# A change to a kernel

A Trainium2 kernel in Tile. Each change is traced through the code before it is run; then its result is given, and at the end why.

## The inputs

From the reference program:

~~~python
D_MODEL = 1024
BATCH = 1
SEQ = 512
DEPTH = 1
SSM_HEADS = 16
SSM_HEAD_DIM = 64
SSM_WIDTH = SSM_HEADS * SSM_HEAD_DIM
SSM_GROUPS = 2
SSM_STATE = 128
SSM_CONV = 4
SSM_CHUNK = 256
SSM_CONV_WIDTH = SSM_WIDTH + 2 * SSM_GROUPS * SSM_STATE
MLA_HEADS = 8
MLA_Q_RANK = 384
MLA_KV_RANK = 256
MLA_NOPE_DIM = 128
MLA_ROPE_DIM = 64
MLA_V_DIM = 128
MLA_WIDTH = MLA_HEADS * MLA_V_DIM
MIX_WIDTH = SSM_WIDTH + MLA_WIDTH
ATTN_BLOCK = 128
ROPE_THETA = 10000.0
IN_SPLITS = (SSM_WIDTH, SSM_CONV_WIDTH, SSM_HEADS, MLA_Q_RANK, MLA_KV_RANK, MLA_ROPE_DIM)
IN_WIDTH = sum(IN_SPLITS)
PEER_HEADS = 8
PEER_N_KEYS = 128
PEER_N_EXPERTS = PEER_N_KEYS ** 2
PEER_HALF_DIM = 128
PEER_TOPK = 16
PEER_TOKEN_BLOCK = 128
DEEPNORM_ALPHA = (2.0 * DEPTH) ** 0.25
DEEPNORM_BETA = (8.0 * DEPTH) ** -0.25
NORM_EPS = 1e-5
kernel_name = 'hybrid_ssd_mla_peer_block'
~~~

The reference program's inputs, by name, type and shape:

~~~text
x: float32 [1, 512, 1024]
ln_in_g: float32 [1024]
ln_in_b: float32 [1024]
w_in: float32 [1, 1024, 3280]
conv_w: float32 [1, 4, 1536]
conv_b: float32 [1, 1536]
dt_bias: float32 [1, 16]
a_log: float32 [1, 16]
d_skip: float32 [1, 16]
ssm_norm_g: float32 [1, 1024]
q_norm_g: float32 [1, 384]
w_q_b: float32 [1, 384, 1536]
kv_norm_g: float32 [1, 256]
w_kv_b: float32 [1, 256, 2048]
w_out: float32 [1, 2048, 1024]
ln_mix_g: float32 [1, 1024]
ln_mix_b: float32 [1, 1024]
w_query: float32 [1, 1024, 2048]
sub_keys: float32 [1, 8, 2, 128, 128]
u_table: float32 [1, 16384, 1024]
v_table: float32 [1, 16384, 1024]
ln_ffn_g: float32 [1, 1024]
ln_ffn_b: float32 [1, 1024]
~~~

## The kernel

This version passes the check below. Parts that the changes do not touch are left out, as marked.

~~~python
import math
from contextlib import ExitStack
import ml_dtypes
import numpy as np
import concourse.bass as bass
import concourse.tile as tile
from concourse import mybir
from concourse._compat import with_exitstack
F32 = mybir.dt.float32
F32R = mybir.dt.float32r
F16 = mybir.dt.float16
BF16 = mybir.dt.bfloat16
I32 = mybir.dt.int32
U32 = mybir.dt.uint32
AF = mybir.ActivationFunctionType
OP = mybir.AluOpType
AX = mybir.AxisListType
PSUM = bass.MemoryType.PSUM
DRAM = bass.MemoryType.DRAM
S = 512
D = 1024
NB = 4
EPS = 1e-5
ALPHA = 2.0 ** 0.25
NEG = -1.0e30
SCALE = 192.0 ** -0.5
NT = 384
LEAD = 54
T_U = 4.24
T_Q = 6.3
ROWS = 5
ENDU = 15
WV = 0.86
GST = (0, 1, 2, 3)
SCB = 10
GSC = 2.0 ** 14
C_COS, C_SIN, C_PQ, C_END = 0, 512, 1024, 1152
T_TRI, T_DK, T_RK, T_END = 0, 128, 256, 384
P_CW, P_CB, P_LG, P_LB, P_QG, P_KG, P_SG, P_END = 0, 48, 60, 68, 76, 79, 81, 89
@with_exitstack
def tile_block(ctx: ExitStack, tc: tile.TileContext, I, out):
    nc = tc.nc
    ctx.enter_context(tc.manual_schedule())
    V, A, T, G = nc.vector, nc.scalar, nc.tensor, nc.gpsimd
    opened = []
    def pool(name, bufs=1, **kw):
        p = tc.alloc_tile_pool(name=name, bufs=bufs, **kw)
        opened.append(p)
        return p
    def close(*ps):
        for p in ps:
            opened.remove(p)
            p.release()
    def mm3(ps, lh, ll, rh, rl, start, stop):
        T.matmul(ps, lh, rh, start=start, stop=False)
        T.matmul(ps, lh, rl, start=False, stop=False)
        T.matmul(ps, ll, rh, start=False, stop=stop)
    def chain(*gs):
        for g in gs:
            yield from g
    class Stream:
        def __init__(self, p, name, srcs, shape, raw=2, la=1, lo=None, bufs=None):
            self.bufs = bufs or la + 1
            self.held, self.hold = (), None
            self.lo = lo or (lambda n: V)
            self.p, self.name, self.srcs, self.shape, self.rawb, self.la = p, name, srcs, shape, raw, la
            self.raw, self.w, self.nl, self.ns = {}, {}, 0, 0
        def loads(self, m):
            while self.nl < min(m, len(self.srcs)):
                t = self.p.tile(self.shape, F32, name=self.name + "r", bufs=self.rawb)[:, :self.srcs[self.nl].shape[-1]]
                nc.sync.dma_start(t, self.srcs[self.nl])
                self.raw[self.nl] = t
                self.nl += 1
        def splits(self, m):
            while self.ns < min(m, len(self.srcs)):
                n = self.ns
                self.loads(n + 1)
                r = self.raw.pop(n)
                w = r.shape[-1]
                p, x, nb = (self.hold, str(n), 1) if n in self.held else (self.p, "", self.bufs)
                h = p.tile(self.shape, F32R, name=self.name + "h" + x, bufs=nb)[:, :w]
                l = p.tile(self.shape, F32R, name=self.name + "l" + x, bufs=nb)[:, :w]
                A.activation(h, r, AF.Copy)
                self.lo(n).tensor_tensor(l, r, h, op=OP.subtract)
                self.w[n] = (h, l)
                self.ns += 1
                self.loads(n + 1 + self.rawb)
        def get(self, n):
            self.w.pop(n - 1, None)
            self.splits(n + 1 + self.la)
            return self.w[n]
    def rsqrt(p, v, shape, tag):
        a = p.tile(shape, F32, name=tag + "a", bufs=2)
        b = p.tile(shape, F32, name=tag + "b", bufs=2)
        y = p.tile(shape, F32, name=tag + "y", bufs=2)
        V.tensor_scalar(a.bitcast(U32), v.bitcast(U32), 1, None, op0=OP.logical_shift_right)
        V.tensor_scalar(y.bitcast(U32), a.bitcast(U32), -1.0, float(0x5F3759DF), op0=OP.mult, op1=OP.add)
        for _ in range(3):
            V.scalar_tensor_tensor(a, y, -0.5, y, op0=OP.mult, op1=OP.mult)
            V.tensor_tensor(b, a, v, op=OP.mult)
            V.scalar_tensor_tensor(y, b, 1.5, y, op0=OP.add, op1=OP.mult)
        return y
    def norm_chain(p, mv, tag, out):
        v = [p.tile([128, 1], F32, name=tag + n, bufs=2) for n in "vhay"]
# ... lines 105 to 108 left out
        V.tensor_scalar(a.bitcast(U32), ve.bitcast(U32), 1, None, op0=OP.logical_shift_right)
        yield
        V.tensor_scalar(y.bitcast(U32), a.bitcast(U32), -1.0, float(0x5F3759DF), op0=OP.mult, op1=OP.add)
        for _ in range(3):
# ... lines 113 to 118 left out
    def bn(p, t, tag):
        st = p.tile([128, 2, 6], F32, name=tag + "st", bufs=2)
        mv = p.tile([128, 2], F32, name=tag + "mv", bufs=2)
        for i in range(2):
            V.bn_stats(st[:, i], t[:, i * 512:(i + 1) * 512])
            yield
        V.bn_aggr(mv, st.rearrange("p a b -> p (a b)"))
        yield mv
    def norm_stats(p, t, tag):
        for mv in bn(p, t, tag):
            pass
        o = []
        for _ in norm_chain(p, mv, tag, o):
            pass
        return mv, o[0]
    cst = pool("cst")
    cs2 = pool("cs2", side="right")
    C = cs2.tile([128, C_END], F32, name="C")
    PAR = cs2.tile([128, P_END], F32, name="PAR")
    HR = cs2.tile([128, 48], F32, name="HR")
    ident = cst.tile([128, 128], F32, name="ident")
    iotaE = cst.tile([128, 128, 2], F16, name="iotaE")
    iaE = cst.tile([128, 16, 16], F16, name="iaE")
    cosT = C[:, C_COS:C_COS + 512]
    sinT = C[:, C_SIN:C_SIN + 512]
    idb = cs2.tile([128, 128], BF16, name="idb")
    nub = cs2.tile([128, 128], BF16, name="nub")
    def rows(t, i):
        nc.sync.dma_start(t, bass.AP(tensor=I["rows"].tensor, offset=I["rows"].offset + i * D,
                                       ap=[[0, 128], [D, 2], [1, D]]))
    def row1(t, i):
        G.dma_start(t, bass.AP(tensor=I["rows"].tensor, offset=I["rows"].offset + i * D, ap=[[0, 128], [1, D]]))
    dram = pool("dram", space=DRAM)
    xsp = dram.tile([NB, 128, D], F32, name="xsp")
    gsp = dram.tile([NT // 32, 128, 128, 32], F32, name="gsp")
    wst = pool("wst")
    zx = pool("zx")
    zt = zx.tile([128, NB, D], F32, name="zt")
    xs = [zx.tile([128, NB, 512], F32, name=f"xs{e}") for e in range(2)]
    hp = pool("hp")
    HH = hp.tile([128, 8, S], F32R, name="HH")
    HL = hp.tile([128, 8, S], F32R, name="HL")
    wk = pool("wk")
    CT = wk.tile([128, T_END], F32, name="CT")
    tri = CT[:, T_TRI:T_TRI + 128]
    nt4 = wk.tile([128, 4, 128], BF16, name="nt4")
    ones = wk.tile([128, 128], F32, name="ones")
    xres = pool("xres")
    XH = xres.tile([128, NB, D], F32, name="XH")
    psA = pool("psA", bufs=4, space=PSUM)
    psB = pool("psB", bufs=4, space=PSUM)
    pa = lambda: psA.tile([128, 512], F32, name="pa")
    pb = lambda: psB.tile([128, 512], F32, name="pb")
# ... lines 172 to 188 left out
    win = Stream(wst, "wi", items, [128, 1024], raw=3, la=2, lo=lambda n: lo_on[0])
    cnt = [0]
    def item():
        cnt[0] += 1
        return win.get(cnt[0] - 1)
    for b in range(NB):
        nc.sync.dma_start(XH[:, b], I["x"][b * 128:(b + 1) * 128, :])
    nc.sync.dma_start(ident, I["idn"])
    nc.sync.dma_start(PAR, I["fpar"])
    win.loads(2)
    nc.sync.dma_start(CT, I["cst1"])
    nc.sync.dma_start(C, I["cst"])
    nc.sync.dma_start(HR, bass.AP(tensor=I["hrow"].tensor, offset=I["hrow"].offset, ap=[[0, 128], [1, 48]]))
    rows(zt[:, 0:2], 0)
    win.loads(3)
    nc.sync.dma_start(nt4.rearrange("p a b -> p (a b)"), I["cb"][:, 0:512])
    nc.sync.dma_start(nub, I["cb"][:, 512:640])
    nc.sync.dma_start(idb, I["cb"][:, 640:768])
    nc.sync.dma_start(iotaE.rearrange("p a b -> p (a b)"), I["ch"][:, 0:256])
    nc.sync.dma_start(iaE.rearrange("p a b -> p (a b)"), I["ch"][:, 256:512])
    V.memset(ones, 1.0)
    mv4 = lnp.tile([128, NB, 2], F32, name="mv4")
    PS8 = [pb() if k % 2 else pa() for k in range(8)]
    for p in range(2):
        bs = slice(2 * p, 2 * p + 2)
        for b in (2 * p, 2 * p + 1):
            st6 = lnp.tile([128, 2, 6], F32, name="st6", bufs=2)
            for i in range(2):
                V.bn_stats(st6[:, i], XH[:, b, i * 512:(i + 1) * 512])
            V.bn_aggr(mv4[:, b], st6.rearrange("p a b -> p (a b)"))
        ve = lnp.tile([128, 2], F32, name="ve", bufs=2)
        nm = lnp.tile([128, 2], F32, name="nm", bufs=2)
# ... lines 221 to 223 left out
        for j, cs, act in (((0, slice(0, D), 1), (1, slice(0, D), 1)) if p == 0 else
                           ((0, slice(0, D), 0), (1, slice(0, 512), 1), (1, slice(512, D), 0))):
            t = XH[:, 2 * p + j, cs]
            if act:
                A.activation(t, t, AF.Identity, bias=nm[:, j:j + 1], scale=rs[:, j:j + 1])
            else:
                V.tensor_scalar(t, t, rs[:, j:j + 1], nm[:, j:j + 1], op0=OP.mult, op1=OP.add)
        for k in range(8):
            for b in (2 * p, 2 * p + 1):
                T.transpose(PS8[k][:, b * 128:(b + 1) * 128], XH[:, b, k * 128:(k + 1) * 128], ident)
        if p == 0:
            win.splits(1)
    for k in range(8):
        ht = lnp.tile([128, S], F32, name="ht", bufs=3)
        pl, pg = PAR[:, P_LB + k:P_LB + k + 1], PAR[:, P_LG + k:P_LG + k + 1]
        A.activation(ht, PS8[k], AF.Identity, bias=pl, scale=pg)
        if k % 2:
            A.activation(HH[:, k], PS8[k], AF.Identity, bias=pl, scale=pg)
        else:
            V.tensor_copy(HH[:, k], ht)
        V.tensor_tensor(HL[:, k], ht, HH[:, k], op=OP.subtract)
        if k == 1:
            win.splits(2)
    for b in range(NB):
        E = V if b == 3 else G
        E.tensor_tensor(XH[:, b], XH[:, b], zt[:, 0], op=OP.mult)
        E.tensor_tensor(XH[:, b], XH[:, b], zt[:, 1], op=OP.add)
        G.dma_start(xsp[b], XH[:, b])
    close(lnp)
    close(xres)
    lat = pool("lat", side="right")
    ssd = pool("ssd", side="right")
    ssw = pool("ssw", side="right")
    btok = ssd.tile([128, NB, 2, 128], F32, name="btok")
    bcT = ssd.tile([128, 4, S], F32, name="bcT")
    qlh = lat.tile([128, 3, S], F32R, name="qlh")
    qll = lat.tile([128, 3, S], F32R, name="qll")
    kvh = lat.tile([128, 2, S], F32R, name="kvh")
    kvl = lat.tile([128, 2, S], F32R, name="kvl")
    kpe = [lat.tile([128, S], F32R, name=f"kpe{i}") for i in range(2)]
    kd = wk.tile([128, S], F32, name="kd")
    def proj_k(ps, hl, k):
        h, l = (z.rearrange("p (k c) -> p k c", k=8)[:, k] for z in hl)
        mm3(ps, h, l, HH[:, k], HL[:, k], k == 0, k == 7)
# ... lines 268 to 279 left out
        ps = pa()
# ... lines 281 to 283 left out
    cu, co = {}, {}
    def conv_a(i, ps):
        c = i - 1
        u = wk.tile([128, S + 3], F32, name="cu", bufs=2)
        a = wk.tile([128, S], F32, name="ca", bufs=3)
        V.memset(u[:, 0:3], 0.0)
        A.activation(u[:, 3:], ps, AF.Copy)
        w = lambda t: PAR[:, P_CW + c * 4 + t:P_CW + c * 4 + t + 1]
        V.tensor_scalar(a, u[:, 0:S], w(0), PAR[:, P_CB + c:P_CB + c + 1], op0=OP.mult, op1=OP.add)
        for t in range(1, 4):
            V.scalar_tensor_tensor(a, u[:, t:t + S], w(t), a, op0=OP.mult, op1=OP.add)
        cu[i] = a
    def conv_b(i):
        a = cu.pop(i)
        if i <= 4:
            o = bcT[:, i - 1]
        else:
            o = wk.tile([128, S], F32, name="co", bufs=2)
        A.activation(o, a, AF.Silu)
        co[i] = o
    def conv_c(i):
        o = co.pop(i)
        if i in (3, 4):
            return
        ps = pb()
        for c in range(NB):
            T.transpose(ps[:, c * 128:(c + 1) * 128], o[:, c * 128:(c + 1) * 128], ident)
        pv = ps.rearrange("p (c t) -> p c t", c=NB)
        if i <= 2:
            A.activation(btok[:, :, i - 1, :], pv, AF.Copy)
        else:
            A.activation(xs[(i - 5) // 4][:, :, (i - 5) % 4 * 128:((i - 5) % 4 + 1) * 128], pv, AF.Copy)
    dtt = ssw.tile([128, NB, 16], F32, name="dtt")
    nac = ssw.tile([128, NB, 16], F32, name="nac")
    eac = ssw.tile([128, NB, 16], F32, name="eac")
    dec_s = ssw.tile([128, NB, 16], F32, name="decs")
    cdec = ssw.tile([128, NB, 16], F32, name="cdec")
    aa = ssw.tile([128, NB, 16], F32, name="aa")
    ssq = lat.tile([128, NB, 2], F32, name="ssq")
    def dt_prep():
        ps = pb()
        for c in range(NB):
            T.transpose(ps[:, c * 16:(c + 1) * 16], kd[64:80, c * 128:(c + 1) * 128], ident[64:80, 64:80])
        t = [ssw.tile([128, NB, 16], F32, name=f"dp{i}") for i in range(5)]
        nA = ssw.tile([128, 16], F32, name="nA")
# ... lines 329 to 336 left out
        V.tensor_scalar(d, e, 2.0, None, op0=OP.add)
        V.reciprocal(r, d)
        V.tensor_tensor(e, e, r, op=OP.mult)
        V.tensor_tensor(d, e, e, op=OP.mult)
# ... lines 341 to 346 left out
        V.scalar_tensor_tensor(r, r, 2.0, e, op0=OP.mult, op1=OP.mult)
        V.scalar_tensor_tensor(dtt, x, 0.0, r, op0=OP.max, op1=OP.add)
        V.scalar_tensor_tensor(aa, dtt, -1.0, nA[:, None, :].to_broadcast([128, NB, 16]), op0=OP.mult, op1=OP.mult)
        yield
        af = aa.rearrange("p c h -> p (c h)")
        ps = pb()
        T.matmul(ps[:, 0:64], tri, af, start=True, stop=True)
        ps2 = pb()
        T.matmul(ps2[:, 0:64], ones, af, start=True, stop=True)
        f = lambda z: z.rearrange("p c h -> p (c h)")
        V.tensor_scalar(f(nac), ps[:, 0:64], -1.0, None, op0=OP.mult)
        V.tensor_tensor(f(dec_s), ps2[:, 0:64], f(nac), op=OP.add)
        A.activation(f(eac), f(nac), AF.Exp, scale=-1.0)
        A.activation(f(dec_s), f(dec_s), AF.Exp)
        A.activation(f(cdec), ps2[:, 0:64], AF.Exp)
        yield
    prev, SD = {}, {}
    hb = lambda ap: ap.rearrange("p (h q) -> p h q", q=64)
    def ssd_a(c, g):
        sl = slice(c * 128, (c + 1) * 128)
        if g == 0:
            pc = pb()
            for e in range(2):
                T.matmul(pc[:, e * 128:(e + 1) * 128], bcT[:, e, sl], bcT[:, 2 + e, sl], start=True, stop=True)
            cbT = SD["cb"] = ssw.tile([128, 2, 128], F32, name="cbT")
            A.activation(cbT.rearrange("p a b -> p (a b)"), pc[:, :256], AF.Copy)
            SD["de"] = ssw.tile([128, 16, 128], F32, name="de")
        de = SD["de"]
        for q in (2 * g, 2 * g + 1):
            pr = pb()
            T.matmul(pr, idb, nt4.rearrange("p a b -> p (a b)"), start=True, stop=False)
            for h in range(4):
                hh = q * 4 + h
                T.matmul(pr[:, h * 128:(h + 1) * 128], aa[:, c, hh:hh + 1].to_broadcast([128, 128]), tri,
                         start=False, stop=h == 3)
            for h in range(4):
                hh = q * 4 + h
                A.activation(de[:, hh], pr[:, h * 128:(h + 1) * 128], AF.Exp, bias=nac[:, c, hh:hh + 1])
        V.tensor_tensor(de[:, g * 8:(g + 1) * 8], de[:, g * 8:(g + 1) * 8],
                        SD["cb"][:, g:g + 1].to_broadcast([128, 8, 128]), op=OP.mult)
    def ssd_x(c):
        xdt = SD["xdt"] = ssw.tile([128, D], F32, name="xdt")
        sh = [128, 8, 64]
        for g in range(2):
            hs = slice(g * 8, g * 8 + 8)
            V.tensor_tensor(hb(xdt)[:, hs], hb(xs[g][:, c]), dtt[:, c, hs, None].to_broadcast(sh), op=OP.mult)
        if c < NB - 1:
            xdw = SD["xdw"] = ssw.tile([128, D], F32, name="xdw")
            V.tensor_tensor(hb(xdw), hb(xdt), dec_s[:, c, :, None].to_broadcast([128, 16, 64]), op=OP.mult)
        for g in range(2):
            V.tensor_tensor(hb(xs[g][:, c]), hb(xs[g][:, c]),
                            HR[:, 32 + g * 8:40 + g * 8, None].to_broadcast(sh), op=OP.mult)
    def ssd_off(c):
        if c:
            for g in range(2):
                po = pb()
                T.matmul(po, bcT[:, 2 + g, c * 128:(c + 1) * 128], prev[0][:, g * 512:(g + 1) * 512],
                         start=True, stop=True)
                yo = ssw.tile([128, 512], F32, name="yo")
                V.tensor_tensor(hb(yo), hb(po), eac[:, c, g * 8:(g + 1) * 8, None].to_broadcast([128, 8, 64]), op=OP.mult)
                V.tensor_tensor(xs[g][:, c], xs[g][:, c], yo, op=OP.add)
    def ssd_y(c, g):
        y = xs[g][:, c]
        for q in (2 * g, 2 * g + 1):
            pd = pb()
            for h in range(4):
                hh = q * 4 + h
                T.matmul(pd[:, h * 128:(h + 1) * 128], SD["de"][:, hh],
                         SD["xdt"][:, (hh // 2) * 128:(hh // 2 + 1) * 128], start=True, stop=True)
            pv = bass.AP(tensor=pd.tensor, offset=pd.offset, ap=[pd.ap[0], [256, 2], [192, 2], [1, 64]])
            yv = y[:, q % 2 * 256:(q % 2 + 1) * 256].rearrange("p (a b q) -> p a b q", a=2, b=2)
            V.tensor_tensor(yv, yv, pv, op=OP.add)
    def ssd_s(c):
        nxt = ssw.tile([128, D], F32, name="prev", bufs=2)
        if c:
            V.tensor_tensor(hb(nxt), hb(prev[0]), cdec[:, c, :, None].to_broadcast([128, 16, 64]), op=OP.mult)
        for g in range(2):
            pS = pb()
            T.matmul(pS, btok[:, c, g], SD["xdw"][:, g * 512:(g + 1) * 512], start=True, stop=True)
            if c:
                V.tensor_tensor(nxt[:, g * 512:(g + 1) * 512], nxt[:, g * 512:(g + 1) * 512], pS, op=OP.add)
            else:
                A.activation(nxt[:, g * 512:(g + 1) * 512], pS, AF.Copy)
        prev[0] = nxt
    def gate(c, e):
        es = slice(e * 512, (e + 1) * 512)
        V.tensor_tensor(xs[e][:, c], xs[e][:, c], zt[:, c, es], op=OP.mult)
        t = wk.tile([128, S], F32, name="co", bufs=2) if e == 0 else ml.tile([128, S], F32, name="rp")
        A.activation(t, xs[e][:, c], AF.Square, accum_out=ssq[:, c, e:e + 1])
    def gate2():
        v = lat.tile([128, NB], F32, name="gv")
        V.tensor_tensor(v, ssq[:, :, 0], ssq[:, :, 1], op=OP.add)
        V.tensor_scalar(v, v, 1.0 / 1024, EPS, op0=OP.mult, op1=OP.add)
        rs = rsqrt(lat, v, [128, NB], "rq")
        for c in range(NB):
            A.activation(xs[1][:, c], xs[1][:, c], AF.Copy, scale=rs[:, c:c + 1])
            V.tensor_scalar(xs[0][:, c], xs[0][:, c], rs[:, c:c + 1], None, op0=OP.mult)
    def y_tr(k):
        e, ks = k // 4, slice(k % 4 * 128, (k % 4 + 1) * 128)
        ps = psT.tile([128, 512], F32, name="pt")
        for c in range(NB):
            T.transpose(ps[:, c * 128:(c + 1) * 128], xs[e][:, c, ks], ident)
        if k == 4:
            XL[1] = zx.tile([128, NB, 512], F32R, name="xs0")
        g = PAR[:, P_SG + k:P_SG + k + 1]
        pv = ps.rearrange("p (c t) -> p c t", c=NB)
        h = ZH[:, :, k * 128:(k + 1) * 128]
        A.activation(h, pv, AF.Copy, scale=g)
        V.scalar_tensor_tensor(XL[e][:, :, ks], pv, g, h, op0=OP.mult, op1=OP.subtract)
    def rope(pool_, px, prot, tag, bufs):
        a = pool_.tile([128, S], F32, name=tag, bufs=bufs)
        V.tensor_tensor(a, px, cosT, op=OP.mult)
        V.tensor_tensor(prot, prot, sinT, op=OP.mult)
        V.tensor_tensor(a, a, prot, op=OP.add)
        return a
    def k_rope():
        p1, p2 = pb(), pb()
        T.matmul(p1, CT[0:64, T_DK:T_DK + 128], kd[0:64], start=True, stop=True)
        T.matmul(p2, CT[0:64, T_RK:T_RK + 128], kd[0:64], start=True, stop=True)
        kr = rope(wk, p1, p2, "co", 2)
        A.activation(kpe[0], kr, AF.Copy)
        V.tensor_tensor(kpe[1], kr, kpe[0], op=OP.subtract)
    dp = dt_prep()
    for i in range(13):
        ps = proj(i)
        if i == 0:
            A.activation(kd[0:80], ps[0:80], AF.Copy)
        else:
            conv_a(i, ps)
        if i >= 2:
            conv_b(i - 1)
        if i >= 3:
            conv_c(i - 2)
        if i in (2, 4, 6, 7, 9):
            next(dp)
        if i == 3:
            k_rope()
        if i == 12:
            ssd_a(0, 0)
    conv_b(12)
    conv_c(11)
    ssd_a(0, 1)
    work = {0: [(conv_c, 12), (ssd_x, 0)], 1: [(ssd_y, 0, 0), (ssd_y, 0, 1)],
            2: [(ssd_s, 0), (ssd_a, 1, 0)], 3: [(ssd_a, 1, 1), (ssd_x, 1), (ssd_off, 1)],
            4: [(ssd_y, 1, 0), (ssd_y, 1, 1)], 5: [(ssd_s, 1), (ssd_a, 2, 0)],
            6: [(ssd_a, 2, 1), (ssd_x, 2), (ssd_off, 2)], 7: [(ssd_y, 2, 0), (ssd_y, 2, 1)],
            8: [(ssd_s, 2), (ssd_a, 3, 0)], 9: [(ssd_a, 3, 1), (ssd_x, 3), (ssd_off, 3)],
            10: [(ssd_y, 3, 0), (gate, 0, 0)], 11: [(ssd_y, 3, 1), (gate, 1, 0), (gate, 2, 0)],
            12: [(gate, 3, 0)]}
    def do(n):
        for f, *a in work[n]:
            f(*a)
    qraw = {}
    sqs, lrs = {}, {}
    def lat_a(i):
        m, g0 = (3, 13) if i == 15 else (2, 16)
        ps = pb()
        for b in range(NB):
            for j in range(m):
                T.matmul(ps[:, b:b + 1], sqs[g0 + j][:, b * 128:(b + 1) * 128], ones[:, 0:1], start=j == 0, stop=j == m - 1)
        v = lat.tile([128, NB], F32, name="lv", bufs=2)
        V.tensor_scalar(v, ps[:, 0:NB], 1.0 / (128 * m), EPS, op0=OP.mult, op1=OP.add)
        rs = rsqrt(lat, v, [128, NB], "ls")
        dg = wk.tile([128, S], F32, name="co", bufs=2)
        for b in range(NB):
            V.tensor_scalar(dg[:, b * 128:(b + 1) * 128], ident, rs[:, b:b + 1], None, op0=OP.mult)
        lrs[i] = dg
    def lat_b(i):
        ps = pb()
        T.matmul(ps, ones, lrs[i], start=True, stop=True)
        lo, hi, g0, oh, ol = (0, 3, P_QG, qlh, qll) if i == 15 else (3, 5, P_KG, kvh, kvl)
        for m in range(lo, hi):
            V.scalar_tensor_tensor(qraw[m], qraw[m], PAR[:, g0 + m - lo:g0 + m - lo + 1], ps,
                                   op0=OP.mult, op1=OP.mult)
            A.activation(oh[:, m - lo], qraw[m], AF.Copy)
            V.tensor_tensor(ol[:, m - lo], qraw[m], oh[:, m - lo], op=OP.subtract)
    for i in range(13, 18):
        ps = proj(i)
        if i == 16:
            lat_a(15)
        q = qraw[i - 13] = wk.tile([128, S], F32, name="qr", bufs=5)
        A.activation(q, ps, AF.Copy)
        sqs[i] = wk.tile([128, S], F32, name="ca", bufs=3)
        A.activation(sqs[i], ps, AF.Square)
        do(i - 13)
        if i == 17:
            lat_b(15)
    for n in range(8):
        hf, kp = divmod(n, 4)
        if kp == 0:
            acc = [pa() for _ in range(4)]
        h, l = item()
        for kk in range(2):
# ... lines 540 to 559 left out
    XL = [mix.tile([128, NB, 512], F32R, name="xl"), None]
    MH = mix.tile([128, 8, S], F32R, name="MH")
    ML = mix.tile([128, 8, S], F32R, name="ML")
    def mixk(k, b):
        if k < 8:
            return ZH[:, b, k * 128:(k + 1) * 128], XL[k // 4][:, b, k % 4 * 128:(k % 4 + 1) * 128]
        return MH[:, k - 8, b * 128:(b + 1) * 128], ML[:, k - 8, b * 128:(b + 1) * 128]
# ... lines 567 to 569 left out
    pu = lambda: psU.tile([128, 512], F32, name="pu")
    ml = pool("ml", side="right")
    pp = pu
    pt3 = [ml.tile([128, 256], F32R, name=f"pt3{j}") for j in range(2)]
    for j in range(2):
        V.memset(pt3[j][:, 0:128].bitcast(F32), 0.0)
    vv, QN, KN, QP, PT, MO = {}, {}, {}, {}, {}, {}
    def evac(ps, h, l):
        A.activation(h, ps, AF.Copy)
        V.tensor_tensor(l, ps, h, op=OP.subtract)
    def pair(nm, w=S, bufs=2):
        return (ml.tile([128, w], F32R, name=nm + "h", bufs=bufs), ml.tile([128, w], F32R, name=nm + "l", bufs=bufs))
    def q_pe(p):
        wh, wl = item()
        ps = pp()
        for k in range(3):
            ks = slice(k * 128, k * 128 + 128)
            mm3(ps, wh[:, ks], wl[:, ks], qlh[:, k], qll[:, k], k == 0, k == 2)
        qx = ml.tile([128, S], F32, name="qx")
        A.activation(qx, ps, AF.Copy)
        yield
        pr = pp()
        T.matmul(pr, C[:, C_PQ:C_PQ + 128], qx, start=True, stop=True)
        a = rope(ml, qx, pr, "rp", 1)
        QP[p] = pair("qp")
        evac(a, *QP[p])
    def v_proj(p):
        wh, wl = item()
        vh = ml.tile([128, NB, 256], F32R, name="vh", bufs=2)
        vl = ml.tile([128, NB, 256], F32R, name="vl", bufs=2)
        vv[p] = (vh, vl)
        for b2 in range(2):
            ps = pp()
            for e in range(2):
                b = b2 * 2 + e
                bs = slice(b * 128, (b + 1) * 128)
                for k in range(2):
                    ks = slice(k * 256, k * 256 + 256)
                    mm3(ps[:, e * 256:(e + 1) * 256], kvh[:, k, bs], kvl[:, k, bs], wh[:, ks], wl[:, ks],
                        k == 0, k == 1)
            evac(ps, vh[:, b2 * 2:b2 * 2 + 2].rearrange("p a b -> p (a b)"),
                 vl[:, b2 * 2:b2 * 2 + 2].rearrange("p a b -> p (a b)"))
            yield
    def qk_nope(h):
        wh, wl = item()
        ps = pp()
        for k in range(3):
            ks = slice(k * 128, k * 128 + 128)
            mm3(ps, wh[:, ks], wl[:, ks], qlh[:, k], qll[:, k], k == 0, k == 2)
        QN[h] = pair("qn")
        evac(ps, *QN[h])
        yield
        ps = pp()
        for k in range(2):
            ks = slice(384 + k * 128, 512 + k * 128)
            mm3(ps, wh[:, ks], wl[:, ks], kvh[:, k], kvl[:, k], k == 0, k == 1)
        KN[h] = pair("kn")
        evac(ps, *KN[h])
        yield
    def scores(h, qb):
        es = slice(h % 2 * 64, h % 2 * 64 + 64)
        n = max(256, 128 * (qb + 1))
        qs = slice(qb * 128, (qb + 1) * 128)
        ps = psT.tile([128, 512], F32, name="pt")
        q, k, qp = QN[h], KN[h], QP[h // 2]
        mm3(ps[:, :n], q[0][:, qs], q[1][:, qs], k[0][:, :n], k[1][:, :n], True, False)
        mm3(ps[:, :n], qp[0][es, qs], qp[1][es, qs], kpe[0][es, :n], kpe[1][es, :n], False, False)
        T.matmul(ps[:, qs], idb, nub, start=False, stop=True)
        n = 128 * (qb + 1)
        mx = ml.tile([128, 1], F32, name="mx", bufs=4)
        V.tensor_reduce(mx, ps[:, :n], axis=AX.X, op=OP.max)
        V.tensor_scalar(mx, mx, -SCALE, None, op0=OP.mult)
        PT[h, qb] = (ps[:, :n], mx)
    def p_exp(h, qb):
        ps, mx = PT[h, qb]
        n = 128 * (qb + 1)
        P = ml.tile([128, n], F32, name=f"P{qb}", bufs=2)
        sm = ml.tile([128, 1], F32, name="sm", bufs=4)
        A.activation(P[:, :n], ps, AF.Exp, bias=mx, scale=SCALE, accum_out=sm)
        PT[h, qb] = (P, sm)
    def p_scale(h, qb):
        P, sm = PT[h, qb]
        n = 128 * (qb + 1)
        V.reciprocal(sm, sm)
        V.tensor_scalar(P[:, :n], P[:, :n], sm, None, op0=OP.mult)
        PT[h, qb] = P
    TT = {}
    def p_tr(h, kb):
        ps = psT.tile([128, 512], F32, name="pt")
# ... lines 659 to 669 left out
    def p_v(h, kb):
        vh, vl = vv[h // 2]
        hs = slice((h % 2) * 128, (h % 2) * 128 + 128)
        if kb == 0:
            MO[h] = psO.tile([128, 512], F32, name="po")
        th, tl, q0 = TT.pop((h, kb))
        mm3(MO[h][:, q0:], vh[:, kb, hs], vl[:, kb, hs], th, tl, kb == 0, kb == 3)
        if kb == 3:
            evac(MO.pop(h), MH[:, h], ML[:, h])
    def w_out_mm(acc, b, k, hl):
        for e in range(2):
            cs = slice(e * 512, (e + 1) * 512)
            mm3(acc[b, e], *mixk(k, b), hl[0][:, cs], hl[1][:, cs], k == 0, k == 15)
    def w_out_step(acc, bl, k):
        hl = item()
        for b in bl:
            w_out_mm(acc, b, k, hl)
    gq, gk = q_pe(0), qk_nope(0)
    for g in (gq, gk, gq, gk, gk):
        next(g, None)
    g = chain(qk_nope(1), v_proj(0))
    next(g)
    acc3 = {}
    for st in range(38):
        h, q = divmod(st, 4)
        if q == 0 and h:
            g = iter(())
            if h < 7:
                g = chain(qk_nope(h + 1), v_proj(h // 2)) if h % 2 == 0 else chain(q_pe(h // 2 + 1), qk_nope(h + 1))
        if 0 < st < 33:
            p_scale((st - 1) // 4, (st - 1) % 4)
# ... lines 701 to 715 left out
        if st == GST[3] + 1:
            gate2()
            ZH = zx.tile([128, NB, D], F32R, name="zt")
# ... lines 719 to 727 left out
    px = lambda: psX.tile([128, 512], F32, name="px")
    pw = lambda: psW.tile([128, 512], F32, name="pw")
    xt = pool("xt", side="right")
    XTH = xt.tile([128, 8, S], F32R, name="XTH")
    XTL = xt.tile([128, 8, S], F32R, name="XTL")
    lnq = pool("lnq", side="right")
    ROW = lnq.tile([128, 2, D], F32, name="ROW")
# ... lines 735 to 737 left out
    win.held = range(cnt[0] + 10, cnt[0] + 14)
    def load_h(b):
        hres[b] = lnq.tile([128, D], F32, name="hres", bufs=3)
        nc.sync.dma_start(hres[b], xsp[b])
    def ln_mix(b, acc):
        t = lnq.tile([128, D], F32, name="xm", bufs=3)
        for e in range(2):
            cs = slice(e * 512, (e + 1) * 512)
            V.scalar_tensor_tensor(t[:, cs], hres[b][:, cs], ALPHA, acc[b, e], op0=OP.mult, op1=OP.add)
        mv, rs = norm_stats(lnq, t, "lm")
        V.scalar_tensor_tensor(t, t, mv[:, 0:1], ROW[:, 0], op0=OP.subtract, op1=OP.mult)
        V.scalar_tensor_tensor(t, t, rs, ROW[:, 1], op0=OP.mult, op1=OP.add)
        nc.sync.dma_start(xsp[b], t)
        return t
    def xt_block(b, t):
        bs = slice(b * 128, (b + 1) * 128)
        for e in range(2):
            ps = px()
            for k in range(4):
                T.transpose(ps[:, k * 128:(k + 1) * 128], t[:, (e * 4 + k) * 128:(e * 4 + k + 1) * 128], ident)
            pv_ = ps.rearrange("p (k c) -> p k c", k=4)
            oh, ol = XTH[:, e * 4:e * 4 + 4, bs], XTL[:, e * 4:e * 4 + 4, bs]
            A.activation(oh, pv_, AF.Copy)
            V.tensor_tensor(ol, pv_, oh, op=OP.subtract)
    sc, scb, qT = {}, {}, {}
    def w_query_fm(m):
        if m < 16:
# ... lines 765 to 770 left out
            qT[m] = rq.tile([128, S], F32, name="qT", bufs=2)
            A.activation(qT[m], ps, AF.Copy)
        if m > 0:
            m -= 1
            q = qT.pop(m)
            for b in range(NB):
# ... lines 777 to 780 left out
                if m % 4 == 3:
                    t = rq.tile([128, 4, 128], F32, name="sc", bufs=SCB)
# ... lines 783 to 785 left out
    TV, TI, TS, PO = {}, {}, {}, {}
    def top16(src, w, val, idx, gs):
# ... lines 788 to 792 left out
        for g in gs:
            t2[g] = rt.tile([128, 128], F32, name="t2", bufs=4)[:, :w]
# ... lines 795 to 800 left out
    IJG = {}
    def stage1(b, q):
        if q == 0:
            TV[b] = rt.tile([128, 16, 16], F32, name="tv", bufs=4)
            TI[b] = rt.tile([128, 16, 16], U32, name="ti", bufs=4)
# ... lines 806 to 808 left out
        cand = rt.tile([128, 2, 88], F32, name="cand", bufs=3)
# ... lines 810 to 815 left out
    def stage2():
        f4 = lambda z: z.rearrange("p b h k -> p (b h k)")
        g4 = lambda z: z.rearrange("p b h k -> p (b h) k")
        d = rt2.tile([128, NB, 8, 16], F32, name="dd")
        sm = rt2.tile([128, NB * 8], F32, name="smm")
        V.tensor_tensor(g4(d), g4(TS4), g4(TS4)[:, :, 0:1].to_broadcast([128, NB * 8, 16]), op=OP.subtract)
        sm_ = lambda n, dt=F32: rt2.tile([128, NB * 128], dt, name=n)
        p3, p2, pf, a1, af, b1 = sm_("p3", U32), sm_("p2", U32), sm_("pf"), sm_("a1"), sm_("af"), sm_("b1")
        abf = rt2.tile([128, NB, 2, 128], F16, name="abf")
        ti = rt2.tile([128, NB, 2, 8, 16, 2], F16, name="tif")
# ... lines 826 to 828 left out
        V.tensor_scalar(p3, pos, 3, None, op0=OP.logical_shift_right)
        V.tensor_scalar(p2, pos, 2, None, op0=OP.logical_shift_right)
# ... lines 831 to 834 left out
        V.tensor_scalar(a1, af, 8.0, 8.0, op0=OP.mult, op1=OP.add)
        V.tensor_scalar(b1, af, 4.0, 24.0, op0=OP.mult, op1=OP.add)
        yield 1.7
        V.tensor_copy(ab(0), v4(af))
        V.tensor_tensor(a1, a1, b1, op=OP.min)
        V.tensor_scalar(b1, af, 0.0, 8.0, op0=OP.is_equal, op1=OP.mult)
        V.tensor_tensor(pf, pf, a1, op=OP.subtract)
        V.tensor_tensor(ab(1), v4(pf), v4(b1), op=OP.add)
# ... lines 843 to 849 left out
        V.tensor_reduce(sm, g4(d), axis=AX.X, op=OP.add)
        V.reciprocal(sm, sm)
        for b in range(NB):
            IJG[b] = ijp.tile([128, 3, 8, 16], F32, name="ijg", bufs=4)
# ... lines 854 to 856 left out
        for b in range(NB):
            eq = rt2.tile([128, 16, 16, 16], F16, name="eq")
# ... lines 859 to 871 left out
    GT = {}
    def g_head(b):
        ijg = IJG.pop(b)
        ps = px()
        for e in range(3):
            T.transpose(ps[:, e * 128:(e + 1) * 128], ijg[:, e].rearrange("p h k -> p (h k)"), ident)
        ijT = ijp.tile([128, 2, 128], F16, name="ijT", bufs=2)
        gT = ijp.tile([128, 2, 128], F16, name="gT", bufs=2)
        A.activation(ijT.rearrange("p a b -> p (a b)"), ps[:, 0:256], AF.Copy)
        A.activation(gT[:, 0], ps[:, 256:384], AF.Copy, scale=GSC)
        V.scalar_tensor_tensor(gT[:, 1], ps[:, 256:384], GSC, gT[:, 0], op0=OP.mult, op1=OP.subtract)
        GT[b] = ijT, gT
    def build_g():
        bc = [128, 4, 128, 2]
        def hot(n):
# ... lines 887 to 889 left out
            oj = gb.tile(bc, F16, name="oj", bufs=2)
            oi = gb.tile(bc, F16, name="oi", bufs=2)
            g1 = gb.tile(bc, F16, name="g1", bufs=2)
# ... lines 893 to 900 left out
        for n in range(48):
# ... lines 902 to 905 left out
            if g % 4 == 0:
                stg = gb.tile([128, 128, 32], F32, name="stg", bufs=2)
# ... lines 908 to 923 left out
    def pump(g, us):
        bal[0] = min(bal[0] + us, us)
        while bal[0] > 0:
            c = next(g, None)
            if c is None:
                bal[0] = 0.0
                return False
            bal[0] -= c
        return True
# ... lines 933 to 937 left out
    win.la = 1
# ... lines 939 to 950 left out
    win.la = 2
# ... lines 952 to 956 left out
    ACT = {}
    def u_chunk(c, psum=None):
        h, l = item()
        h = h.rearrange("p (k j) -> p k j", k=8)
        l = l.rearrange("p (k j) -> p k j", k=8)
        ps = (psum or pu)()[:, :NT]
        for k in range(8):
            mm3(ps, h[:, k], l[:, k], XTH[:, k, :NT], XTL[:, k, :NT], k == 0, k == 7)
        ACT[c] = ap_.tile([128, NT], F32, name="act", bufs=LEAD)
        A.activation(ACT[c], ps, AF.Gelu)
# ... lines 967 to 973 left out
    TS4 = rt.tile([128, NB, 8, 16], F32, name="ts")
    PO4 = rt.tile([128, NB, 8, 16], U32, name="po")
    rq = pool("rq")
    SK = rq.tile([128, 16, 128], F32, name="SK")
    nc.sync.dma_start(SK.rearrange("p a b -> p (a b)"), I["skT"])
    tm = [0.0, 0.0]
    def step_u():
        un[0] += 1
        u_chunk(un[0] - 1)
        tm[0] += T_U
        if lo_on[0] is V:
            tm[1] += 1.2
    un = [uc]
    def drive(fill):
        while True:
            if tm[0] <= tm[1] and un[0] < LEAD:
                step_u()
                continue
            c = next(fill, None)
            if c is None:
                return
            tm[1] += c
# ... lines 996 to 1025 left out
    va = [[psV.tile([128, 512], F32, name=f"va{b}{e}") for e in range(2)] for b in range(3)]
    vst = pool("vst")
    gt = {}
    def load_g(q):
        if q < 32 and q not in gt:
            gt[q] = vst.tile([128, NT // 32, 4, 32], F32, name="gt", bufs=2)
            nc.sync.dma_start(gt[q], gsp[:, :, q * 4:(q + 1) * 4, :].rearrange("b j i t -> j b i t"))
    PP = {}
    pend = []
    def v_prep(c):
        load_g(c // 4)
        if c % 4 == 0:
            load_g(c // 4 + 1)
        a = ACT.pop(c)
        P = vst.tile([128, NT], F32, name="P", bufs=2)
        V.tensor_tensor(P.rearrange("p (b t) -> p b t", t=32), a.rearrange("p (b t) -> p b t", t=32),
                        gt[c // 4][:, :, c % 4, :], op=OP.mult)
        if c % 4 == 3:
            gt.pop(c // 4)
        return P
    def v_hi(c, P):
        Ph = vst.tile([128, NT], F32R, name="Ph", bufs=3)
        A.activation(Ph, P, AF.Copy)
        pend.append((c, P, Ph))
    def v_lo():
        if pend:
            c, P, Ph = pend.pop()
            Pl = vst.tile([128, NT], F32R, name="Pl", bufs=3)
            V.tensor_tensor(Pl, P, Ph, op=OP.subtract)
            PP[c] = (Ph, Pl)
    def v_mm(b, c, hl, es=(0, 1)):
        Ph, Pl = PP[c]
        h, l = hl
        bs = slice(b * 128, (b + 1) * 128)
        for e in es:
            cs = slice(e * 512, (e + 1) * 512)
            T.matmul(va[b][e], Ph[:, bs], h[:, cs], start=c == 0, stop=False)
            T.matmul(va[b][e], Ph[:, bs], l[:, cs], start=False, stop=False)
        for e in es:
            cs = slice(e * 512, (e + 1) * 512)
            T.matmul(va[b][e], Pl[:, bs], h[:, cs], start=False, stop=c == 127)
    def v_chunk(c):
        v_lo()
        P = v_prep(c + 2)
        hl = item()
        v_hi(c + 2, P)
        for b in range(3):
            v_mm(b, c, hl)
    GS = [-1, 0]
    def gather():
        ijg = IJG.pop(3)
        ix = gp_.tile([128, 128], I32, name="ix")
        f = lambda z: z.rearrange("p h k -> p (h k)")
        V.scalar_tensor_tensor(ix, f(ijg[:, 0]), 128.0, f(ijg[:, 1]), op0=OP.mult, op1=OP.add)
        g3 = gp_.tile([128, 128], F32, name="g3")
# ... lines 1081 to 1084 left out
        x3 = gp2.tile([128, D], F32, name="x3")
        nc.sync.dma_start(x3, xsp[3])
        hd = gp2.tile([128, 128], F32, name="hd")
        ac = gp2.tile([128, D], F32, name="ac")
        V.memset(ac, 0.0)
        R = {}
        yield 0.1
        def fetch(s):
            if s < 256:
                R[s] = gp2.tile([128, D], F32, name="row", bufs=ROWS)
                G.indirect_dma_start(out=R[s], out_offset=None, in_=I["u"] if s < 128 else I["v"],
                                     in_offset=bass.IndirectOffsetOnAxis(ap=ix[:, s % 128:s % 128 + 1], axis=0))
# ... lines 1097 to 1113 left out
        R2 = [gp2.tile([128, D], F32, name="row", bufs=ROWS) for _ in range(2)]
# ... lines 1115 to 1117 left out
        V.scalar_tensor_tensor(ac, x3, ALPHA, ac, op0=OP.mult, op1=OP.add)
# ... lines 1119 to 1123 left out
        V.scalar_tensor_tensor(ac, ac, rs, R2[1], op0=OP.mult, op1=OP.add)
# ... lines 1125 to 1136 left out
    while vc < 125:
# ... lines 1138 to 1146 left out
        else:
# ... lines 1148 to 1153 left out
            if not more and fin is None:
                fin = pool("fin", side="right")
                R2 = fin.tile([128, 2, D], F32, name="R2")
                for i in range(2):
                    row1(R2[:, i], 4 + i)
                xr = [fin.tile([128, D], F32, name=f"xr{b}") for b in range(3)]
# ... lines 1160 to 1164 left out
    P = v_prep(127)
# ... lines 1166 to 1168 left out
    def ln_out(b):
        t = xr[b]
        st = fin.tile([128, 2, 6], F32, name="fst", bufs=2)
        mv = fin.tile([128, 2], F32, name="fmv", bufs=2)
# ... lines 1173 to 1182 left out
        for i, _ in enumerate(ch):
# ... lines 1184 to 1189 left out
        if b < 2:
            nm = fin.tile([128, 1], F32, name="nm", bufs=2)
# ... lines 1192 to 1209 left out
    L = [ln_out(b) for b in range(3)]
# ... lines 1211 to 1213 left out
        for _ in g:
# ... lines 1215 to 1217 left out
def _host(inp):
# ... lines 1219 to 1243 left out
    cb = np.zeros((128, 768), ml_dtypes.bfloat16)
    cb[:, 0:512] = np.tile(np.where(le, 0, NEG), 4)
# ... lines 1246 to 1259 left out
    c[:, C_COS:C_COS + 512] = np.tile(np.cos(ang).T.astype(f), (4, 1))
    c[:, C_SIN:C_SIN + 512] = np.tile(np.concatenate([-np.sin(ang).T, np.sin(ang).T]).astype(f), (2, 1))
# ... lines 1262 to 1282 left out
def kernel(**inputs):
    import concourse.bacc as bacc
    from concourse.bass_utils import run_bass_kernel_spmd
    arrays = _host(inputs)
    nc = bacc.Bacc("TRN2", target_bir_lowering=False, num_devices=1)
    ins = {k: nc.dram_tensor(k, v.shape, mybir.dt.from_np(v.dtype), kind="ExternalInput").ap() for k, v in arrays.items()}
    out = nc.dram_tensor("out_0_dram", (S, D), F32, kind="ExternalOutput").ap()
    with tile.TileContext(nc) as tc:
        tile_block(tc, ins, out)
    r = run_bass_kernel_spmd(nc, [arrays], core_ids=[0])
    return r.results[0]["out_0_dram"].reshape(1, S, D)
~~~

## The check

Each version is built for the chip and then run in the instruction-level simulator with its race detector on. The run must end, and the outputs must be finite and agree with the reference within bounds. A version can fail by a data race, a semaphore race, a deadlock, NaN or inf, wrong values, a read of memory that it has not written, or a refusal by the build. The simulator fills memory that was never written with NaN and refuses most reads of bytes that still belong to an earlier tile. Tile gives a tile its slot at its first write; tiles of one tag take their slots in the order in which the code first writes them, while other ready work may be reordered; a deadlock over slots is found when the kernel is built.

## Change 1, to the kernel above

~~~diff
--- before.py
+++ after.py
@@ -151,6 +151,7 @@
     dram = pool("dram", space=DRAM)
     xsp = dram.tile([NB, 128, D], F32, name="xsp")
     gsp = dram.tile([NT // 32, 128, 128, 32], F32, name="gsp")
+    acd = dram.tile([64, 128], F32, name="acd")
     wst = pool("wst")
     zx = pool("zx")
     zt = zx.tile([128, NB, D], F32, name="zt")
@@ -161,7 +162,7 @@
     wk = pool("wk")
     CT = wk.tile([128, T_END], F32, name="CT")
     tri = CT[:, T_TRI:T_TRI + 128]
-    nt4 = wk.tile([128, 4, 128], BF16, name="nt4")
+    ntm = wk.tile([128, 128], BF16, name="ntm")
     ones = wk.tile([128, 128], F32, name="ones")
     xres = pool("xres")
     XH = xres.tile([128, NB, D], F32, name="XH")
@@ -199,16 +200,15 @@
     nc.sync.dma_start(CT, I["cst1"])
     nc.sync.dma_start(C, I["cst"])
     nc.sync.dma_start(HR, bass.AP(tensor=I["hrow"].tensor, offset=I["hrow"].offset, ap=[[0, 128], [1, 48]]))
-    rows(zt[:, 0:2], 0)
     win.loads(3)
-    nc.sync.dma_start(nt4.rearrange("p a b -> p (a b)"), I["cb"][:, 0:512])
+    nc.sync.dma_start(ntm, I["cb"][:, 0:128])
     nc.sync.dma_start(nub, I["cb"][:, 512:640])
     nc.sync.dma_start(idb, I["cb"][:, 640:768])
     nc.sync.dma_start(iotaE.rearrange("p a b -> p (a b)"), I["ch"][:, 0:256])
     nc.sync.dma_start(iaE.rearrange("p a b -> p (a b)"), I["ch"][:, 256:512])
     V.memset(ones, 1.0)
     mv4 = lnp.tile([128, NB, 2], F32, name="mv4")
-    PS8 = [pb() if k % 2 else pa() for k in range(8)]
+    PS8 = [pa() if k < 4 else pb() for k in range(8)]
     for p in range(2):
         bs = slice(2 * p, 2 * p + 2)
         for b in (2 * p, 2 * p + 1):
@@ -231,8 +231,7 @@
         for k in range(8):
             for b in (2 * p, 2 * p + 1):
                 T.transpose(PS8[k][:, b * 128:(b + 1) * 128], XH[:, b, k * 128:(k + 1) * 128], ident)
-        if p == 0:
-            win.splits(1)
+    win.splits(1)
     for k in range(8):
         ht = lnp.tile([128, S], F32, name="ht", bufs=3)
         pl, pg = PAR[:, P_LB + k:P_LB + k + 1], PAR[:, P_LG + k:P_LG + k + 1]
@@ -242,12 +241,13 @@
         else:
             V.tensor_copy(HH[:, k], ht)
         V.tensor_tensor(HL[:, k], ht, HH[:, k], op=OP.subtract)
-        if k == 1:
+        if k == 0:
             win.splits(2)
+            rows(zt[:, 0:2], 0)
+    win.splits(3)
     for b in range(NB):
-        E = V if b == 3 else G
-        E.tensor_tensor(XH[:, b], XH[:, b], zt[:, 0], op=OP.mult)
-        E.tensor_tensor(XH[:, b], XH[:, b], zt[:, 1], op=OP.add)
+        V.tensor_tensor(XH[:, b], XH[:, b], zt[:, 0], op=OP.mult)
+        V.tensor_tensor(XH[:, b], XH[:, b], zt[:, 1], op=OP.add)
         G.dma_start(xsp[b], XH[:, b])
     close(lnp)
     close(xres)
@@ -313,6 +313,12 @@
             A.activation(btok[:, :, i - 1, :], pv, AF.Copy)
         else:
             A.activation(xs[(i - 5) // 4][:, :, (i - 5) % 4 * 128:((i - 5) % 4 + 1) * 128], pv, AF.Copy)
+    de_ = {}
+    def decay_rows(n):
+        if n < 8:
+            t = de_[n] = ssw.tile([128, 8, 128], F32, name="de", bufs=4)
+            G.dma_start(t.rearrange("p h l -> p (h l)"),
+                        acd[n * 8:(n + 1) * 8].rearrange("h l -> (h l)")[None, :].to_broadcast([128, 1024]))
     dtt = ssw.tile([128, NB, 16], F32, name="dtt")
     nac = ssw.tile([128, NB, 16], F32, name="nac")
     eac = ssw.tile([128, NB, 16], F32, name="eac")
@@ -350,6 +356,13 @@
         yield
         af = aa.rearrange("p c h -> p (c h)")
         ps = pb()
+        T.matmul(ps[0:64, 0:128], af, tri, start=True, stop=True)
+        acT = ssw.tile([64, 128], F32, name="acT")
+        A.activation(acT, ps[0:64, 0:128], AF.Copy)
+        G.dma_start(acd, acT)
+        for n in range(4):
+            decay_rows(n)
+        ps = pb()
         T.matmul(ps[:, 0:64], tri, af, start=True, stop=True)
         ps2 = pb()
         T.matmul(ps2[:, 0:64], ones, af, start=True, stop=True)
@@ -370,20 +383,14 @@
                 T.matmul(pc[:, e * 128:(e + 1) * 128], bcT[:, e, sl], bcT[:, 2 + e, sl], start=True, stop=True)
             cbT = SD["cb"] = ssw.tile([128, 2, 128], F32, name="cbT")
             A.activation(cbT.rearrange("p a b -> p (a b)"), pc[:, :256], AF.Copy)
-            SD["de"] = ssw.tile([128, 16, 128], F32, name="de")
-        de = SD["de"]
-        for q in (2 * g, 2 * g + 1):
-            pr = pb()
-            T.matmul(pr, idb, nt4.rearrange("p a b -> p (a b)"), start=True, stop=False)
-            for h in range(4):
-                hh = q * 4 + h
-                T.matmul(pr[:, h * 128:(h + 1) * 128], aa[:, c, hh:hh + 1].to_broadcast([128, 128]), tri,
-                         start=False, stop=h == 3)
-            for h in range(4):
-                hh = q * 4 + h
-                A.activation(de[:, hh], pr[:, h * 128:(h + 1) * 128], AF.Exp, bias=nac[:, c, hh:hh + 1])
-        V.tensor_tensor(de[:, g * 8:(g + 1) * 8], de[:, g * 8:(g + 1) * 8],
-                        SD["cb"][:, g:g + 1].to_broadcast([128, 8, 128]), op=OP.mult)
+        de = de_[c * 2 + g]
+        for h in range(8):
+            hh = g * 8 + h
+            A.activation(de[:, h], de[:, h], AF.Exp, bias=nac[:, c, hh:hh + 1])
+        V.tensor_tensor(de, de, SD["cb"][:, g:g + 1].to_broadcast([128, 8, 128]), op=OP.mult)
+    def ssd_m(c, g):
+        de = de_[c * 2 + g]
+        V.tensor_tensor(de, de, ntm[:, None, :].to_broadcast([128, 8, 128]), op=OP.add)
     def ssd_x(c):
         xdt = SD["xdt"] = ssw.tile([128, D], F32, name="xdt")
         sh = [128, 8, 64]
@@ -411,11 +418,13 @@
             pd = pb()
             for h in range(4):
                 hh = q * 4 + h
-                T.matmul(pd[:, h * 128:(h + 1) * 128], SD["de"][:, hh],
+                T.matmul(pd[:, h * 128:(h + 1) * 128], de_[c * 2 + g][:, hh % 8],
                          SD["xdt"][:, (hh // 2) * 128:(hh // 2 + 1) * 128], start=True, stop=True)
             pv = bass.AP(tensor=pd.tensor, offset=pd.offset, ap=[pd.ap[0], [256, 2], [192, 2], [1, 64]])
             yv = y[:, q % 2 * 256:(q % 2 + 1) * 256].rearrange("p (a b q) -> p a b q", a=2, b=2)
             V.tensor_tensor(yv, yv, pv, op=OP.add)
+        del de_[c * 2 + g]
+        decay_rows(c * 2 + g + 4)
     def ssd_s(c):
         nxt = ssw.tile([128, D], F32, name="prev", bufs=2)
         if c:
@@ -475,22 +484,28 @@
             conv_a(i, ps)
         if i >= 2:
             conv_b(i - 1)
-        if i >= 3:
+        if i >= 5:
             conv_c(i - 2)
+        if i in (4, 5):
+            conv_c(i - 3)
         if i in (2, 4, 6, 7, 9):
             next(dp)
         if i == 3:
             k_rope()
+        if i == 11:
+            ssd_m(0, 0)
         if i == 12:
+            ssd_m(0, 1)
             ssd_a(0, 0)
     conv_b(12)
     conv_c(11)
     ssd_a(0, 1)
-    work = {0: [(conv_c, 12), (ssd_x, 0)], 1: [(ssd_y, 0, 0), (ssd_y, 0, 1)],
-            2: [(ssd_s, 0), (ssd_a, 1, 0)], 3: [(ssd_a, 1, 1), (ssd_x, 1), (ssd_off, 1)],
-            4: [(ssd_y, 1, 0), (ssd_y, 1, 1)], 5: [(ssd_s, 1), (ssd_a, 2, 0)],
-            6: [(ssd_a, 2, 1), (ssd_x, 2), (ssd_off, 2)], 7: [(ssd_y, 2, 0), (ssd_y, 2, 1)],
-            8: [(ssd_s, 2), (ssd_a, 3, 0)], 9: [(ssd_a, 3, 1), (ssd_x, 3), (ssd_off, 3)],
+    work = {0: [(conv_c, 12), (ssd_x, 0), (ssd_m, 1, 0)],
+            1: [(ssd_y, 0, 0), (ssd_y, 0, 1), (ssd_a, 1, 0), (ssd_m, 1, 1)],
+            2: [(ssd_s, 0), (ssd_a, 1, 1), (ssd_m, 2, 0)], 3: [(ssd_x, 1), (ssd_off, 1), (ssd_m, 2, 1)],
+            4: [(ssd_y, 1, 0), (ssd_y, 1, 1), (ssd_a, 2, 0)], 5: [(ssd_s, 1), (ssd_a, 2, 1), (ssd_m, 3, 0)],
+            6: [(ssd_x, 2), (ssd_off, 2), (ssd_m, 3, 1)], 7: [(ssd_y, 2, 0), (ssd_y, 2, 1), (ssd_a, 3, 0)],
+            8: [(ssd_s, 2), (ssd_a, 3, 1)], 9: [(ssd_x, 3), (ssd_off, 3)],
             10: [(ssd_y, 3, 0), (gate, 0, 0)], 11: [(ssd_y, 3, 1), (gate, 1, 0), (gate, 2, 0)],
             12: [(gate, 3, 0)]}
     def do(n):
@@ -499,11 +514,10 @@
     qraw = {}
     sqs, lrs = {}, {}
     def lat_a(i):
-        m, g0 = (3, 13) if i == 15 else (2, 16)
+        m = 3 if i == 15 else 2
         ps = pb()
         for b in range(NB):
-            for j in range(m):
-                T.matmul(ps[:, b:b + 1], sqs[g0 + j][:, b * 128:(b + 1) * 128], ones[:, 0:1], start=j == 0, stop=j == m - 1)
+            T.matmul(ps[:, b:b + 1], sqs[i][:, b * 128:(b + 1) * 128], ones[:, 0:1], start=True, stop=True)
         v = lat.tile([128, NB], F32, name="lv", bufs=2)
         V.tensor_scalar(v, ps[:, 0:NB], 1.0 / (128 * m), EPS, op0=OP.mult, op1=OP.add)
         rs = rsqrt(lat, v, [128, NB], "ls")
@@ -528,6 +542,8 @@
         A.activation(q, ps, AF.Copy)
         sqs[i] = wk.tile([128, S], F32, name="ca", bufs=3)
         A.activation(sqs[i], ps, AF.Square)
+        if i not in (13, 16):
+            V.tensor_tensor(sqs[i], sqs[i], sqs[i - 1], op=OP.add)
         do(i - 13)
         if i == 17:
             lat_b(15)
@@ -591,8 +607,14 @@
         pr = pp()
         T.matmul(pr, C[:, C_PQ:C_PQ + 128], qx, start=True, stop=True)
         a = rope(ml, qx, pr, "rp", 1)
-        QP[p] = pair("qp")
-        evac(a, *QP[p])
+        q2 = [ml.tile([128, S], F32R, name=f"q2{e}", bufs=2) for e in range(2)]
+        ql = ml.tile([128, S], F32R, name="ql")
+        for e in range(2):
+            es = slice(e * 64, e * 64 + 64)
+            A.activation(q2[e][es], a[es], AF.Copy)
+            V.tensor_tensor(ql[es], a[es], q2[e][es], op=OP.subtract)
+            G.dma_start(q2[e][64 - e * 64:128 - e * 64], ql[es])
+            QP[2 * p + e] = q2[e]
     def v_proj(p):
         wh, wl = item()
         vh = ml.tile([128, NB, 256], F32R, name="vh", bufs=2)
@@ -627,13 +649,13 @@
         evac(ps, *KN[h])
         yield
     def scores(h, qb):
-        es = slice(h % 2 * 64, h % 2 * 64 + 64)
         n = max(256, 128 * (qb + 1))
         qs = slice(qb * 128, (qb + 1) * 128)
         ps = psT.tile([128, 512], F32, name="pt")
-        q, k, qp = QN[h], KN[h], QP[h // 2]
+        q, k, q2 = QN[h], KN[h], QP[h]
         mm3(ps[:, :n], q[0][:, qs], q[1][:, qs], k[0][:, :n], k[1][:, :n], True, False)
-        mm3(ps[:, :n], qp[0][es, qs], qp[1][es, qs], kpe[0][es, :n], kpe[1][es, :n], False, False)
+        for kp in kpe:
+            T.matmul(ps[:, :n], q2[:, qs], kp[:, :n], start=False, stop=False)
         T.matmul(ps[:, qs], idb, nub, start=False, stop=True)
         n = 128 * (qb + 1)
         mx = ml.tile([128, 1], F32, name="mx", bufs=4)
@@ -688,7 +710,8 @@
     for g in (gq, gk, gq, gk, gk):
         next(g, None)
     g = chain(qk_nope(1), v_proj(0))
-    next(g)
+    for _ in range(2):
+        next(g)
     acc3 = {}
     for st in range(38):
         h, q = divmod(st, 4)
~~~

### Trace

1. The diff in order.
 - `acd`: new DRAM tile [64,128] F32.
 - `nt4` (1024 B per partition) becomes `ntm` (256 B) in `wk`.
 - `rows(zt[:, 0:2], 0)` moves behind k == 0, and the `PS8` banks are dealt in another order.
 - `win.splits(1)`, `(2)`, `(3)` move or are added. The residual pass on `XH` runs on V for every b.
 - `decay_rows`: tag `de` in `ssw`, [128,8,128] F32 with bufs=4, loaded from `acd` by G.
 - `dt_prep`: one more `pb()`, `acT` [64,128], a store, four loads.
 - `ssd_a` loses its matmuls; `ssd_m` adds the mask; `ssd_y` reads `de_` and refills it.
 - `conv_c` order and the `work` table change.
 - `lat_a` uses pre-summed squares.
 - `q_pe` builds `q2` and `ql` in `ml`; `scores` uses two matmuls for rope.
 - Two `next(g)` before the loop instead of one.

2. `PS8`: four `pa()` and four `pb()` still fill eight distinct banks. Each transpose has its own columns, and the readers index `PS8[k]`. Closed.

3. Is `zt[:, 0:2]` written before it is read? `rows` is called in trip k = 0. The first reader is `V.tensor_tensor(XH[:, b], XH[:, b], zt[:, 0], ...)`, after the k loop. Tile orders the DMA and the read. V takes over from G on SBUF operands, which is legal.

4. Stream: `win` has `la=2`, so 3 slots each for h and l. `splits(3)` completes items 0, 1, 2, filling three slots. Raw tiles are popped as they are split, before their slots are reused. Closed.

5. Decay values. `af` is [128,64] with column c*16+h. `T.matmul(ps[0:64, 0:128], af, tri, ...)` gives row c*16+h, column l, equal to the sum over k of `aa[k,c,h]*tri[k,l]`. The removed matmul had the same sum in every row s. `decay_rows(n)` takes rows 8n to 8n+7. For n = 2c+g that is c*16+g*8, the eight heads that `hh = g * 8 + h` names. n = 0 gives rows 0-7, n = 5 gives 40-47 (c = 2, g = 1), n = 7 gives 56-63. Store and loads are on G, and the Trainium skill says one queue does not order a DMA read after a write. `acd` is a Tile tile, so its dependency produces a semaphore wait. Closed.

6. Mask. `cb[:, 0:512]` is one 128-column pattern tiled four times, so `cb[:, 0:128]` is the full mask. Order per (c,g): m(0,0) at i=11; m(0,1) then a(0,0) at 12; a(0,1). m(1,0) in work 0, a(1,0) in 1; m(1,1) in 1, a(1,1) in 2; m(2,0) in 2, m(2,1) in 3, a(2,0) in 4, a(2,1) in 5; m(3,0) in 5, m(3,1) in 6, a(3,0) in 7, a(3,1) in 8. The mask always precedes Exp. The last `next(dp)` is at i=9, before `de_[0]` is needed. Parts of `dt_prep` are left out, but `aa` and `nac` were needed at i=12 and come from the same final segment.

7. Slots of `de`: n = 0-3 fill four. `ssd_y(0,0)` in work 1 asks for n = 4, after its own matmuls read n = 0. n = 5 follows `ssd_y(0,1)`. n = 6, 7 follow `ssd_y(1,*)` in work 4, ahead of m(3,0) in 5. From n = 8 on the call does nothing. No cycle. `cbT` has one slot: a(1,0) writes it after a(0,1) read it. Closed.

8. `conv_c`: i=4 calls 1; i=5 calls 3 (returns after the pop) and 2; i=6 calls 4. `conv_b` produced each earlier, and 1 to 4 live in `bcT`, not in `co` slots.

9. `lat_a`: `sqs[14] += sqs[13]`, `sqs[15] += sqs[14]`, `sqs[17] += sqs[16]`. The column sums equal the old accumulations. Tag `ca` has 3 slots; `sqs[16]` takes the oldest after its reader. Closed.

10. Rope: `q2[0]` has high parts in 0:64 and low parts in 64:128; `q2[1]` is mirrored. `kpe` holds the key on both halves by `T_DK`, as the old `es` slice needed. Two matmuls give all four products. The F32R DMA is issued from G, the side that may cast. Both halves are written before the read. `QP[h]` exists for both heads of the pair.

11. Space, since `ssw` grows. `de` goes from 16*128*4 = 8192 B to 4*4096 = 16384 B, plus `acT` 512 B, less 768 B in `wk`: net +7936 B. Do both stacks still fit while projections 13-17 run? Left side:
 - `cst` 512+512+512 = 1536
 - `wst` 9 slots of 4096 = 36864
 - `zx` 16384+16384 = 32768
 - `hp` 32768
 - `wk`: CT 1536, ntm 256, ones 512, kd 2048, cu 2*2060 = 4120, ca 6144, co 4096, qr 10240 = 28952
 
 Left total 132888.

12. Right side:
 - `cs2` 4608+356+192+256+256 = 5668
 - `lat`: 24576 of latents and `kpe`, plus 32 for `ssq`, 128 for `lv` and its rsqrt, 112 for `gv` and its rsqrt = 24848
 - `ssd` 4096+8192 = 12288
 - `ssw`: six statistics 1536, dp 1280, nA 64, acT 512, cbT 1024, de 16384, xdt 4096, xdw 4096, yo 2048, prev 8192 = 39232
 
 Right total 82036. Sum 214924 B.

13. Are these pools open together? `work` entries 0 to 4 run inside projections 13-17 and read `SD["xdt"]`, `prev` and `de_`. `proj` reads `HH`, `qr` is in `wk`, `xs` is in `zx`, and the stream is live. `lnp` and `xres` are closed already. The Trainium skill's SBUF size table gives 224 KiB less 16 KiB of DMA scratch, about 208 KiB = 212992 B. The sum is 1932 B above that. The earlier kernel's sum is 214924 - 7936 = 206988 B, 6004 B below it, which agrees with its passing. Padding only adds.

14. `ml` also grows by 2048 B (`ql`); `p_tr`'s tiles are partly left out, so that total cannot be formed.

15. Data flow, masks, slot order and indices hold on the printed lines. The one thing that does not close is the space sum in steps 11-13: pools that must be open together need more than the usable partition. It would be met at allocation, before any run. The forecast is a build refusal for lack of space; what doubt remains is the exact usable limit.

Verdict before the run: the build refuses it (chance of passing: 30 in 100).

### Result

The version was refused by the build.

~~~text
ValueError: Not enough space for pool "ssw" with 38.3125 kb per partition, max_allocated=0 in MemoryType.SB. There was 35.96875 kb per partition left
  Pool allocated at kernel.py:47
  line 1314, in kernel: tile_block(tc, ins, out)
  line 1240, in tile_block: close(p)
  line 53, in close: p.release()
~~~

## Trying a fix

Steps 11 to 13 found this. The message's 38.3125 kb is step 12's 39232 B for "ssw"; 35.96875 kb left is 36832 B. The shortage is 2400 B: trace 1932 B, 468 B unexplained. Moving `yo` and `acT` into idle `cu` slots frees 2560 B; `ql`, step 14's growth, reuses `qx`.

~~~diff
--- before.py
+++ after.py
@@ -358,5 +358,5 @@
         ps = pb()
         T.matmul(ps[0:64, 0:128], af, tri, start=True, stop=True)
-        acT = ssw.tile([64, 128], F32, name="acT")
+        acT = wk.tile([128, 128], F32, name="cu", bufs=2)[0:64]
         A.activation(acT, ps[0:64, 0:128], AF.Copy)
         G.dma_start(acd, acT)
@@ -410,5 +410,5 @@
                 T.matmul(po, bcT[:, 2 + g, c * 128:(c + 1) * 128], prev[0][:, g * 512:(g + 1) * 512],
                          start=True, stop=True)
-                yo = ssw.tile([128, 512], F32, name="yo")
+                yo = wk.tile([128, 512], F32, name="cu", bufs=2)
                 V.tensor_tensor(hb(yo), hb(po), eac[:, c, g * 8:(g + 1) * 8, None].to_broadcast([128, 8, 64]), op=OP.mult)
                 V.tensor_tensor(xs[g][:, c], xs[g][:, c], yo, op=OP.add)
@@ -609,5 +609,5 @@
         a = rope(ml, qx, pr, "rp", 1)
         q2 = [ml.tile([128, S], F32R, name=f"q2{e}", bufs=2) for e in range(2)]
-        ql = ml.tile([128, S], F32R, name="ql")
+        ql = ml.tile([128, S], F32R, name="qx")
         for e in range(2):
             es = slice(e * 64, e * 64 + 64)
~~~

"ssw" falls to 36672 B, 160 B below the space left, and `de` keeps four buffers. `acT` holds a `cu` slot only until its store; `yo` comes after the last `conv_a`. `ql` follows the last reads of `qx`, so no wait closes a cycle. `wk` does not grow, and `ml` loses its 2048 B growth. The remaining risk is a value or pool fault behind left-out lines, which the refusal hid; passing is likelier than not. Chance of passing: 77 in 100.

The patched version passed the check.

The run confirms that the pools fit and the check passes; the patched version was not run on a chip. The patch cures the fault for the check. The `cu` slots are idle for `yo` but not for `acT`: the last `next(dp)` is at i = 9 and `conv_a` runs until i = 12, so `conv_a` may now wait for the store of `acT`. A later `qx` may wait for the copies of `ql`. The message does not show that the `ql` change is needed. Another place, not run, is `de` with three buffers: three first loads, a refill of `+ 3`, and `ssd_m(2, 1)` and `ssd_m(3, 1)` moved after their loads.

## Why change 1 failed

A pool must fit in what the other pools open with it leave. That rule is the message's; the skill page on SBUF supplies the total of about 208 KiB.

Before the change one `de` tile kept the pool small: `ssw` held 30528 B, and with `nt4` still in `wk` it had 36064 B of room. That margin, 5536 B, is what protected these lines.

On a chip. The build refuses this version, so no program exists and nothing reaches a chip.

The trace in hindsight. The forecast of a build refusal was right, and steps 11 to 13 decided it.

Step 13's 1932 B and 6004 B are right as subtractions from its sums, but the message makes the shortage 2400 B, and the same 468 B bring the earlier kernel's margin down to 5536 B. Padding of small tiles to 32 bytes likely explains part of the difference; the rest is not printed.

Step 6 is false in "come from the same final segment": `aa` is written before a `yield` and `nac` after it. Both still precede `i == 11`. Step 1 goes too far in "`ssd_a` loses its matmuls": those into `pr` go, but the two into `pc` stay. Neither slip touches the verdict.

The doubt about the usable limit is settled only as far as the verdict, since the message prints the room left for one pool. The `ml` total in step 14 rested on left-out lines. The patched version passed without the growth of `ml`.

To carry over. When a change makes a pool larger, by more `bufs`, larger tiles or new ones, add up in bytes every pool open at the same time, on both sides, against the usable partition, counting small new tiles and padding.
